# A change to a kernel

A Trainium2 kernel in Tile. Each change is traced through the code before it is run; then its result is given, and at the end why.

## The inputs

From the reference program:

~~~python
D_MODEL = 2048
BATCH = 1
SEQ = 512
DEPTH = 2
DEC_BATCH = 8
DEC_SEQ = 16
PAST_LEN = 256
CHUNK = 64
N_A = DEPTH // 2
N_B = DEPTH - N_A
EXPAND_A = 2
E_A = EXPAND_A * D_MODEL
POOL_WINDOWS = (2, 4, 8, 16)
N_POOL_GROUPS = len(POOL_WINDOWS)
G_A = E_A // N_POOL_GROUPS
POOL_PAD = max(POOL_WINDOWS) - 1
N_HEADS = 16
HEAD_DIM = D_MODEL // N_HEADS
W_B = N_HEADS * HEAD_DIM
Q_BLOCK = 128
EPS = 1e-6
F_BIAS_MEAN = 3.0
kernel_name = 'yoco_pool_fox_streaming_step'
_drawn_inputs = setup_inputs
def setup_inputs(seed: int = 0) -> dict:
    key = jax.random.key(seed)
    ks = jax.random.split(key, 20)
    f32 = jnp.float32
    nrm = lambda k, s: jax.random.normal(k, s, f32)
    return {
        'x_prompt': nrm(ks[0], (BATCH, SEQ, D_MODEL)),
        'x_sample': nrm(ks[1], (DEC_BATCH, DEC_SEQ, D_MODEL)),
        'cache_k': nrm(ks[2], (DEC_BATCH, PAST_LEN, N_HEADS, HEAD_DIM)),
        'cache_v': nrm(ks[3], (DEC_BATCH, PAST_LEN, N_HEADS, HEAD_DIM)),
        'cache_logf': jax.nn.log_sigmoid(F_BIAS_MEAN + nrm(ks[4], (DEC_BATCH, PAST_LEN, N_HEADS))),
        'state_pool': nrm(ks[5], (N_A, DEC_BATCH, POOL_PAD, E_A)),
        'norm_a': 1.0 + 0.02 * nrm(ks[6], (N_A, D_MODEL)),
        'w_in_a': nrm(ks[7], (N_A, D_MODEL, 2 * E_A)) * D_MODEL ** -0.5,
        'w_grp_a': nrm(ks[8], (N_A, N_POOL_GROUPS, G_A, G_A)) * G_A ** -0.5,
        'scale_a': 1.0 + 0.02 * nrm(ks[9], (N_A, E_A)),
        'w_out_a': nrm(ks[10], (N_A, E_A, D_MODEL)) * E_A ** -0.5,
        'norm_kv': 1.0 + 0.02 * nrm(ks[11], (D_MODEL,)),
        'w_kv': nrm(ks[12], (D_MODEL, 2 * W_B + N_HEADS)) * D_MODEL ** -0.5,
        'b_f': F_BIAS_MEAN + 0.1 * nrm(ks[13], (N_HEADS,)),
        'norm_b': 1.0 + 0.02 * nrm(ks[14], (N_B, D_MODEL)),
        'w_in_b': nrm(ks[15], (N_B, D_MODEL, 2 * W_B)) * D_MODEL ** -0.5,
        'w_out_b': nrm(ks[16], (N_B, W_B, D_MODEL)) * W_B ** -0.5,
        'norm_f': 1.0 + 0.02 * nrm(ks[17], (D_MODEL,)),
    }
def setup_inputs(seed=0):
    import zlib
    import numpy as np
    out = dict(_drawn_inputs(seed))
    spreads = {}
    factors = {'cache_logf': 8.6,
     'norm_a': 2.772,
     'scale_a': 5.918,
     'norm_kv': 2.903,
     'norm_b': 8.0,
     'norm_f': 7.971}
    for name, (base, spread) in spreads.items():
        noise = np.random.default_rng([zlib.crc32(name.encode()), seed]).standard_normal(out[name].shape)
        drawn = base * np.exp(spread * noise) if base else spread * noise
        out[name] = __import__('jax').numpy.asarray(drawn.astype(out[name].dtype))
    for name, factor in factors.items():
        out[name] = (out[name] * factor).astype(out[name].dtype)
    return out
~~~

## The kernel

This version passes the check below. Parts that the changes do not touch are left out, as marked.

~~~python
import numpy as np
from contextlib import ExitStack
import concourse.bass as bass
import concourse.tile as tile
from concourse import mybir
from concourse._compat import with_exitstack
from concourse.masks import make_identity
F32 = mybir.dt.float32
F32R = mybir.dt.float32r
AF = mybir.ActivationFunctionType
ALU = mybir.AluOpType
AX = mybir.AxisListType
PSUM = bass.MemoryType.PSUM
DRAM = bass.MemoryType.DRAM
P = 128
D = 2048
KT = D // P
NP = 512
NB = 8
NI = 16
NS = NB * NI
NT = NP + NS
TT = NT // P
HALF = NT // 2
E_A = 4096
G_A = 1024
PAST = 256
H = 16
PAD = 15
EPS = 1e-6
NEG = -1.0e30
SEG = PAD + NI
UW = PAD + NP + NB * SEG
@with_exitstack
def tile_yoco_step(ctx, tc, i, o):
    nc = tc.nc
    dma = nc.sync.dma_start
    store = nc.sync.dma_start
    const = ctx.enter_context(tc.tile_pool(name="const", bufs=1))
    big = ctx.enter_context(tc.tile_pool(name="big", bufs=1))
    wp = ctx.enter_context(tc.tile_pool(name="wp", bufs=1))
    dram = ctx.enter_context(tc.tile_pool(name="dram", bufs=1, space=DRAM))
    def csel(t, view, pattern, op, fill, base, cm):
        nc.gpsimd.affine_select(out=view, in_=view, pattern=pattern, compare_op=op, fill=fill, base=base,
                                channel_multiplier=cm)
    def newton_rsqrt(pool, v, r, shape, tag):
        a = pool.tile(shape, F32, tag=tag, name=tag)
        nc.scalar.activation(a, v, AF.Sqrt)
        nc.vector.reciprocal(r, a)
        nc.vector.tensor_tensor(a, r, r, op=ALU.mult)
        nc.vector.tensor_tensor(a, a, v, op=ALU.mult)
        nc.vector.tensor_scalar(a, a, -0.5, 1.5, op0=ALU.mult, op1=ALU.add)
# ... lines 53 to 60 stand in the diff
    cols = const.tile([P, 80], F32, name="cols")
    na_c, sc_c, nkv_c, nb_c = cols[:, 0:16], cols[:, 16:48], cols[:, 48:64], cols[:, 64:80]
    R = const.tile([P, NT], F32, name="R")
    ps = ctx.enter_context(tc.tile_pool(name="ps", bufs=1, space=PSUM))
    def split(hi, lo, x):
        nc.scalar.activation(hi, x, AF.Copy)
        nc.vector.tensor_tensor(lo, x, hi.bitcast(F32), op=ALU.subtract)
    def wchunk(src, nk, nn, scale=None):
        raw = wp.tile([P, nk, nn], F32, tag="raw", name="raw", bufs=4)
        dma(raw, src)
        if scale is not None:
            nc.vector.tensor_tensor(raw, raw, scale.unsqueeze(2).to_broadcast([P, nk, nn]), op=ALU.mult)
        hi = wp.tile([P, nk, nn], F32R, tag="whi", name="whi", bufs=3)
        lo = wp.tile([P, nk, nn], F32R, tag="wlo", name="wlo", bufs=3)
        split(hi, lo, raw)
        return hi, lo
    def mm3(acc_, wh, wl, xh, xl, first, last):
# ... lines 78 to 89 stand in the diff
    woutb = i["w_out_b"][0].rearrange("(kt p) n -> p kt n", p=P)
    wout = i["w_out_a"][0].rearrange("(kt p) n -> p kt n", p=P)
# ... lines 92 to 97 stand in the diff
            count[0] += 1
            if count[0] % 3 == 0:
                return psa.tile([P, 2, 512], F32, tag="mmx", name="mmx")
            return ps.tile([P, 2, 512], F32, tag="mm", name="mm", bufs=2)
        def load_rows(names, c0):
            rows = pa.tile([96, P], F32, tag="s0", name="rows")
            r0 = 0
            for nm in names:
                v = i[nm] if len(i[nm].shape) == 1 else i[nm][0]
                n = v.shape[0] // P
                dma(rows[r0 : r0 + n, :], v.rearrange("(r c) -> r c", c=P))
                r0 += n
            pc = tbank()
            transpose(pc[:, :r0], rows[:r0, :], r0)
            nc.vector.tensor_copy(cols[:, c0 : c0 + r0], pc[:, :r0])
        xq = [pa.tile([P, 4, TT, 256], F32, tag=t, name="xq") for t in ("dh", "dl")]
        ssq = pa.tile([P, TT, 2], F32, tag="mh", name="ssq", bufs=2)
        def load_eighth(e):
            x = xq[e // 4][:, e % 4]
            cs = slice(e * 256, (e + 1) * 256)
            dma(x[:, 4, :], i["x_sample"].rearrange("b s d -> (b s) d")[:, cs])
# ... lines 119 to 148 stand in the diff
            rs = pa.tile([P, TT], F32, tag="s1", name="rs")
            newton_rsqrt(pa, v, rs, [P, TT], "nr")
            for t in range(TT):
                dg = pa.tile([P, P], F32, tag="us", name="dg")
                nc.vector.tensor_scalar_mul(dg, ident, rs[:, t : t + 1])
# ... lines 154 to 164 stand in the diff
                        kk = 2 * c + k
# ... lines 166 to 195 stand in the diff
                    e0 = 2 * sh - 1
                    nc.vector.tensor_tensor(nx[:, e0:], cur[:, e0:], cur[:, e0 - sh : UW - sh], op=ALU.add)
                    cur, sh = nx, sh * 2
                dd = pa.tile([P, NT], F32, tag="tmp", name="dd")
                nc.vector.tensor_tensor(dd[:, : w - 1], cur[:, PAD : PAD + w - 1], inv[:, : w - 1], op=ALU.mult)
                nc.vector.tensor_tensor(dd[:, : w - 1], dd[:, : w - 1], ub[:, PAD : PAD + w - 1], op=ALU.subtract)
                nc.vector.scalar_tensor_tensor(dd[:, w - 1 : NP], cur[:, PAD + w - 1 : PAD + NP], 1.0 / w,
                                               ub[:, PAD + w - 1 : PAD + NP], op0=ALU.mult, op1=ALU.subtract)
                cseg = cur[:, PAD + NP :].rearrange("p (b s) -> p b s", s=SEG)
# ... lines 205 to 223 stand in the diff
            sg = pa.tile([P, 2, NT], F32, tag="sg", name="sg")
            for b in range(2):
                nc.vector.tensor_tensor(halves(sg[:, b, :]), pp[b][:, :, :HALF], halves(R), op=ALU.mult)
                nc.scalar.activation(sg[:, b, :], sg[:, b, :], AF.Silu)
            return sg
        def y_pair(g, p, sg):
            wg = i["w_grp_a"][0, g].rearrange("(kt p) n -> p kt n", p=P)
            pp = gemm_pair(wg[:, :, p * 2 * P : (p + 1) * 2 * P], 8, lambda k: (d8[0][:, k, :], d8[1][:, k, :]))
            mh = pa.tile([P, 2, NT], F32R, tag="mh", name="mh", bufs=2)
            ml = pa.tile([P, 2, NT], F32R, tag="ml", name="ml", bufs=2)
            for b in range(2):
                t = sg[:, b, :]
                e = g * 8 + p * 2 + b
                nc.vector.scalar_tensor_tensor(halves(t), pp[b][:, :, :HALF], sc_c[:, e : e + 1], halves(t), op0=ALU.mult,
                                               op1=ALU.mult)
                split(mh[:, b, :], ml[:, b, :], t)
            return mh, ml
        def out_pairs(g, p, m, after=None):
            k0 = g * 8 + p * 2
            for c in range(8):
                pp = gemm_pair(wout[:, k0 : k0 + 4, c * 2 * P : (c + 1) * 2 * P], 4,
                               lambda k: (m[k // 2][0][:, k % 2, :], m[k // 2][1][:, k % 2, :]))
                for b in range(2):
                    a = halves(acc[:, 2 * c + b, :])
                    nc.vector.tensor_tensor(a, pp[b][:, :, :HALF], a, op=ALU.add)
# ... lines 249 to 266 stand in the diff
            m = []
            for p in range(4):
                sg = gate_pair(g, p)
                if p == 2:
                    out_pairs(g, 0, m)
                    m = []
                m.append(y_pair(g, p, sg))
            pend = (g, 2, m)
        xh = big.tile([P, KT, NT], F32R, tag="xh", name="xh2")
        xl = big.tile([P, KT, NT], F32R, tag="xl", name="xl2")
        sq = pa.tile([P, NT], F32, tag="s0", name="sq")
        def after(k):
            split(xh[:, k, :], xl[:, k, :], acc[:, k, :])
            s = pa.tile([P, NT], F32, tag="tmp", name="sqk")
            if k == 0:
                nc.scalar.activation(sq, acc[:, k, :], AF.Square)
            else:
                nc.scalar.activation(s, acc[:, k, :], AF.Square)
# ... lines 285 to 296 stand in the diff
        psb = ctx2.enter_context(tc.tile_pool(name="psb", bufs=1, space=PSUM))
        Fq = pb.tile([P, 4, H], F32, name="Fq")
        FqS = pb.tile([P, 2, H], F32, name="FqS")
# ... lines 300 to 325 stand in the diff
                transpose(a[:, j * P : (j + 1) * P], t[:, j * P : (j + 1) * P])
            nc.scalar.activation(n[:, :4, :].rearrange("p t d -> p (t d)"), a, AF.Copy)
            yield
            b = tbank()
            transpose(b[:, :P], t[:, NP:NT])
# ... lines 331 to 338 stand in the diff
            kl = pb.tile([P, NP], F32R, tag="kl", name="kl")
            split(kh, kl, kt[:, :NP])
            return kt, kh, kl
        def v_block(h, kt):
            kn = pb.tile([P, TT, P], F32, tag="kn", name="kn")
            pp = proj(wkv, D + h * P, nkv_c, natural(kt, kn, o["k_prompt"], o["k_sample"], h))
            vt = pb.tile([P, NT], F32, tag="vt", name="vt")
            nc.vector.tensor_tensor(halves(vt), pp[:, :, :HALF], halves(R), op=ALU.mult)
            return vt
        def v_rows(h, vt, v):
            vn = pb.tile([P, TT, P], F32, tag="vn", name="vn")
            yield from natural(vt, vn, o["v_prompt"], o["v_sample"], h)
            vh = pb.tile([P, 3, P], F32R, tag="vh", name="vh")
            vl = pb.tile([P, 3, P], F32R, tag="vl", name="vl")
            split(vh, vl, vn[:, :3, :])
            v.extend((vn, vh, vl))
        def stream_rows(pi):
            for t in range(TT):
                for q in range(4):
                    a = tbank()
                    for j in range(4):
                        transpose(a[:, j * P : (j + 1) * P], acc[:, 4 * q + j, t * P : (t + 1) * P])
                    xr = pi.tile([P, 512], F32, tag="xr", name="xr", bufs=3)
                    nc.scalar.activation(xr, a, AF.Copy)
# ... lines 363 to 368 stand in the diff
            btri = pi.tile([P, NB, NI], F32, name="btri")
            nc.gpsimd.memset(btri, 1.0)
            csel(btri, btri, [[16, NB], [1, NI]], ALU.is_ge, 0.0, 0, -1)
            csel(btri, btri, [[-16, NB], [0, NI]], ALU.is_ge, 0.0, 0, 1)
            bm = pi.tile([P, NB], F32, name="bm")
            nc.gpsimd.memset(bm, 1.0)
            csel(bm, bm, [[-16, NB]], ALU.is_ge, 0.0, 0, 1)
            csel(bm, bm, [[16, NB]], ALU.is_ge, 0.0, 15, -1)
            sel2 = pi.tile([P, 2, 4, 32], F32, name="sel2")
            nc.gpsimd.memset(sel2, 0.0)
            csel(sel2, sel2[:, :, :, :NI], [[-64, 2], [-16, 4], [-1, NI]], ALU.not_equal, 1.0, 0, 1)
            cl = pi.tile([P, 2, NB, H], F32, name="cl")
            for kb in range(2):
                dma(cl[:, kb], i["cache_logf"][:, kb * P : (kb + 1) * P, :].rearrange("b p h -> p b h"))
            cl0, cl1 = (cl[:, kb].rearrange("p b h -> p (b h)") for kb in range(2))
            pcf = tbank()
            nc.tensor.matmul(pcf[:, :P], tri, cl0, start=True, stop=True)
            nc.tensor.matmul(pcf[:, P : 2 * P], ones, cl0, start=True, stop=False)
            nc.tensor.matmul(pcf[:, P : 2 * P], tri, cl1, start=False, stop=True)
            nc.tensor.matmul(pcf[:, 2 * P : 3 * P], ones, cl0, start=True, stop=False)
            nc.tensor.matmul(pcf[:, 2 * P : 3 * P], ones, cl1, start=False, stop=True)
            fc = pi.tile([P, 2, P], F32, name="fc")
            nc.vector.tensor_copy(fc, pcf[:, : 2 * P].rearrange("p (k n) -> p k n", n=P))
            tot = pi.tile([P, NB, H], F32, name="tot")
            nc.vector.tensor_tensor(tot, pcf[:, 2 * P : 3 * P].rearrange("p (b h) -> p b h", h=H),
                                    bm.unsqueeze(2).to_broadcast([P, NB, H]), op=ALU.mult)
            tots = pi.tile([P, H], F32, name="tots")
            nc.vector.tensor_reduce(tots, tot.rearrange("p b h -> p h b"), axis=AX.X, op=ALU.add)
            yield
            pft = tbank()
            for kb in range(2):
                transpose(pft[:, kb * P : (kb + 1) * P], fc[:, kb, :])
            fcs = pi.tile([P, PAST], F32, name="fcs")
            nc.vector.tensor_copy(fcs, pft[:, :PAST])
            dma(scC, fcs)
            yield
            pl = ps.tile([P, 2, 512], F32, tag="mm", name="pl", bufs=2)
            for k in range(KT):
                q = k % 4
                for n in range(2):
                    nc.tensor.matmul(pl[32 * q : 32 * q + 32, n, :HALF], wr[:, k, :], acc[:, k, n * HALF : (n + 1) * HALF],
                                     start=(k < 4), stop=(k >= 12))
            lt = pi.tile([P, NT], F32, name="lt")
            nc.vector.tensor_tensor(halves(lt), pl[:, :, :HALF], halves(R), op=ALU.mult)
            sel = pi.tile([P, H], F32, name="sel")
# ... lines 414 to 416 left out
            yield
            pz = tbank()
            for t in range(TT):
                nc.tensor.matmul(pz[:, t * H : (t + 1) * H], lt[:, t * P : (t + 1) * P], sel, start=True, stop=True)
            bf = pi.tile([P, H], F32, name="bf")
            dma(bf, i["b_f"].partition_broadcast(P))
            NZ = TT * H
            z = pi.tile([P, NZ], F32, name="z")
            nc.vector.tensor_tensor(z.rearrange("p (t h) -> p t h", h=H), pz[:, :NZ].rearrange("p (t h) -> p t h", h=H),
                                    bf.unsqueeze(1).to_broadcast([P, TT, H]), op=ALU.add)
# ... lines 427 to 471 left out
            pq = tbank()
# ... lines 473 to 480 left out
        pk = ctx2.enter_context(tc.tile_pool(name="pk", bufs=1))
# ... lines 482 to 493 left out
        def q_block(h, also=None):
            qt = pk.tile([P, NP], F32, tag="qt", name="qt")
            qs = qss[h % 2]
            pp = proj(winb, h * P, nb_c, also)
            sc = float(P) ** -0.5
            nc.vector.scalar_tensor_tensor(qt[:, :HALF], pp[:, 0, :HALF], sc, R[:, :HALF], op0=ALU.mult, op1=ALU.mult)
            nc.vector.scalar_tensor_tensor(qt[:, HALF:], pp[:, 1, : NP - HALF], sc, R[:, HALF:NP], op0=ALU.mult,
                                           op1=ALU.mult)
            nc.vector.scalar_tensor_tensor(qs[:, :, :NI], pp[:, 1, NP - HALF : HALF].rearrange("p (b s) -> p b s", s=NI), sc,
                                           R[:, NP:].rearrange("p (b s) -> p b s", s=NI), op0=ALU.mult, op1=ALU.mult)
            qh = pk.tile([P, NP], F32R, tag="qh", name="qh")
            ql = pk.tile([P, NP], F32R, tag="ql", name="ql")
            split(qh, ql, qt)
            return qt, qh, ql, qs.rearrange("p b s -> p (b s)")
        def gate_block(h, also=None):
            sg = pb.tile([P, NT], F32, tag="vt", name="sgb")
            pp = proj(winb, D + h * P, nb_c, also)
            nc.vector.tensor_tensor(halves(sg), pp[:, :, :HALF], halves(R), op=ALU.mult)
            nc.scalar.activation(sg, sg, AF.Silu)
            if h == H - 1:
                while work:
                    tick()
            nc.vector.tensor_tensor(og[:, h, :], og[:, h, :], sg, op=ALU.mult)
        def load_sums(h):
            fk = pk.tile([P, NP], F32, tag="fk", name="fk")
            dma(fk, scP[h].partition_broadcast(P))
            fs = pk.tile([P, 2, PAST + NS], F32, tag="fs", name="fs")
            for q in range(4):
                dma(fs[32 * q : 32 * q + 32, :, :PAST],
                    scC.rearrange("(g q h) k -> q h g k", g=2, q=4)[q, h].partition_broadcast(32))
            for g in range(2):
                dma(fs[:, g, PAST:], scN[h].partition_broadcast(P))
            return fk, fs
        def load_keys(h):
            kc = pk.tile([P, 2 * NB, P], F32, tag="kc", name="kc")
            dma(kc, i["cache_k"][:, :, h, :].rearrange("b (k p) d -> p (b k) d", p=P))
            return kc
        def load_values(h):
            vc = pk.tile([P, 2 * NB, P], F32, tag="vc", name="vc")
            dma(vc, i["cache_v"][:, :, h, :].rearrange("b (k p) d -> p (b k) d", p=P))
            return vc
        def attn(h, kt, kh, kl, v, q_, fk, fs, kc, vc):
# ... lines 536 to 553 left out
            def new(t):
# ... lines 555 to 569 left out
                rw = pk.tile([P, 1], F32, tag="rw", name="rw", bufs=2)
                nc.scalar.activation(s, s, AF.Exp, bias=mx, accum_out=rw)
                nc.vector.reciprocal(rw, rw)
                nc.vector.tensor_scalar_mul(s, s, rw)
            def turn_new(t):
                kw = (t + 1) * P
                ts = slice(t * P, kw)
                a = tbank()
                for j in range(t + 1):
                    transpose(a[:, j * P : (j + 1) * P], pr[t][:, j * P : (j + 1) * P])
                n = min(t + 1, 3)
                av = a[:, : n * P].rearrange("p (j q) -> p j q", q=P)
                nc.scalar.activation(pth[:, :n, ts], av, AF.Copy)
                nc.vector.tensor_tensor(ptl[:, :n, ts], av, pth[:, :n, ts].bitcast(F32), op=ALU.subtract)
                if t == 3:
                    nc.scalar.activation(pt3, a[:, 3 * P :], AF.Copy)
            kct = pk.tile([P, NB * P], F32, tag="kct", name="kct")
            turn_keys(kct, 0, 0)
            if h:
                yield
            turn_keys(kct, 0, 1)
            yield
            while not q_:
                yield
            qt, qh, ql, qsf = q_
            s2 = pk2.tile([P, 2, PAST + NS], F32, tag="s2", name="s2")
            pr = [pk2.tile([P, (t + 1) * P], F32, tag=f"p{t}", name="pr") for t in range(4)]
            running(kct, 0)
            new(0)
            yield
            kct = pk.tile([P, NB * P], F32, tag="kct", name="kct")
            turn_keys(kct, 1, 0)
            yield
            turn_keys(kct, 1, 1)
            yield
            new(1)
            yield
            running(kct, 1)
            nc.vector.tensor_tensor(s2[:, :, PAST:], s2[:, :, PAST:], smf, op=ALU.add)
            mx = pk.tile([P, 2], F32, tag="mx2", name="mx2", bufs=2)
            nc.vector.tensor_reduce(mx, s2, axis=AX.X, op=ALU.max, negate=True)
            rw = pk.tile([P, 2], F32, tag="rw2", name="rw2", bufs=2)
            for g in range(2):
                nc.scalar.activation(s2[:, g, :], s2[:, g, :], AF.Exp, bias=mx[:, g : g + 1], accum_out=rw[:, g : g + 1])
# ... lines 614 to 616 left out
            yield
            new(2)
            yield
            new(3)
            yield
            pth = pk2.tile([P, 3, NP], F32R, tag="pth", name="pth")
            ptl = pk2.tile([P, 3, NP], F32R, tag="ptl", name="ptl")
            turn_new(0)
            turn_new(1)
# ... lines 626 to 639 stand in the diff
            po = psb.tile([P, 512], F32, tag="s", name="po", bufs=2)
            for g in range(2):
                for q in range(4):
                    for kb in range(2):
                        nc.tensor.matmul(po[32 * q : 32 * q + 32, g * P : (g + 1) * P], pts[:, g, kb, 32 * q : 32 * q + 32],
                                         vc[:, 2 * (4 * g + q) + kb, :], start=(kb == 0), stop=False)
                nc.tensor.matmul(po[:, g * P : (g + 1) * P], pts[:, g, 2, :], vn[:, 4, :], start=False, stop=True)
                if g == 0:
                    yield
            ob = pk2.tile([P, 2, P], F32, tag="ob", name="ob")
            nc.vector.tensor_copy(ob, po[:, : 2 * P].rearrange("p (g d) -> p g d", g=2))
            yield
            op = psb.tile([P, 512], F32, tag="s", name="op", bufs=2)
            for j in range(3):
                js = slice(j * P, NP)
                nc.tensor.matmul(op[:, js], vh[:, j, :], pth[:, j, js], start=(j == 0), stop=False)
                nc.tensor.matmul(op[:, js], vh[:, j, :], ptl[:, j, js], start=False, stop=False)
                nc.tensor.matmul(op[:, js], vl[:, j, :], pth[:, j, js], start=False, stop=False)
            nc.tensor.matmul(op[:, 3 * P :], vn[:, 3, :], pt3, start=False, stop=True)
            nc.scalar.activation(og[:, h, :NP], op, AF.Copy)
            a = tbank()
            for g in range(2):
                transpose(a[:, g * P : (g + 1) * P], ob[:, g, :])
# ... lines 663 to 717 stand in the diff
        split(oh[:, h, :], ol[:, h, :], og[:, h, :])
    yn = big.tile([P, TT, D], F32, tag="acc", name="yn")
    with tc.tile_pool(name="pc", bufs=1) as pc, tc.tile_pool(name="psc", bufs=1, space=PSUM) as psc:
        nf = pc.tile([P, D], F32, name="nf")
        dma(nf, i["norm_f"].partition_broadcast(P))
        ssq = pc.tile([P, TT, 4], F32, name="ssq")
        def mmx(out, t, wh, wl, k, first, last):
            ts = slice(t * P, (t + 1) * P)
            nc.tensor.matmul(out, oh[:, k, ts], wh, start=first, stop=False)
            nc.tensor.matmul(out, ol[:, k, ts], wh, start=False, stop=False)
            nc.tensor.matmul(out, oh[:, k, ts], wl, start=False, stop=last)
        def rows_done(out, t, n):
            y = yn[:, t, n * 512 : (n + 1) * 512]
            nc.vector.tensor_tensor(y, out, y, op=ALU.add)
            junk = pc.tile([P, 512], F32, tag="junk", name="junk", bufs=2)
            nc.scalar.activation(junk, y, AF.Square, accum_out=ssq[:, t, n : n + 1])
            nc.vector.tensor_tensor(y, y, nf[:, n * 512 : (n + 1) * 512], op=ALU.mult)
        def finish_rows(t):
            v = pc.tile([P, 1], F32, tag="v", name="v", bufs=2)
            nc.vector.tensor_reduce(v, ssq[:, t, :], axis=AX.X, op=ALU.add)
            nc.vector.tensor_scalar(v, v, 1.0 / D, EPS, op0=ALU.mult, op1=ALU.add)
            r = pc.tile([P, 1], F32, tag="r", name="r", bufs=2)
            newton_rsqrt(pc, v, r, [P, 1], "n2")
            dst = o["y_prompt"][0][t * P : (t + 1) * P, :] if t < 4 else o["y_sample"].rearrange("b s d -> (b s) d")
            for q in range(2):
                c = slice(q * 1024, (q + 1) * 1024)
                if q:
                    nc.scalar.activation(yn[:, t, c], yn[:, t, c], AF.Copy, scale=r)
                else:
                    nc.vector.tensor_scalar_mul(yn[:, t, c], yn[:, t, c], r)
                store(dst[:, c], yn[:, t, c])
        for n in range(4):
            cs = slice(n * 512, (n + 1) * 512)
            dma(yn[:, :, cs], xres[:, :, cs])
            u = [ps.tile([P, 2, 512], F32, tag="mm", name="mmf", bufs=2) for _ in range(2)]
            f = psc.tile([P, 512], F32, tag="f", name="f", bufs=2)
            outs = [u[0][:, 0, :], u[0][:, 1, :], u[1][:, 0, :], u[1][:, 1, :], f]
            if n < 3:
                ws = []
                for k in range(H):
                    wh, wl = wchunk(woutb[:, k, cs].unsqueeze(1), 1, 512)
                    if k < H - 2:
                        for t in range(TT):
                            mmx(outs[t], t, wh[:, 0], wl[:, 0], k, k == 0, False)
                    else:
                        ws.append((wh, wl, k))
                for t in range(TT):
                    for wh, wl, k in ws:
                        mmx(outs[t], t, wh[:, 0], wl[:, 0], k, False, k == H - 1)
                    rows_done(outs[t], t, n)
            else:
                fh = pc.tile([P, H, 512], F32R, name="fh")
                fl = pc.tile([P, H, 512], F32R, name="fl")
                for k in range(H):
                    raw = wp.tile([P, 1, 512], F32, tag="raw", name="raw", bufs=4)
                    dma(raw, woutb[:, k, cs].unsqueeze(1))
# ... lines 774 to 800 left out
~~~

## The check

Each version is built for the chip and then run in the instruction-level simulator with its race detector on. The run must end, and the outputs must be finite and agree with the reference within bounds. A version can fail by a data race, a semaphore race, a deadlock, NaN or inf, wrong values, a read of memory that it has not written, or a refusal by the build. The simulator fills memory that was never written with NaN and refuses most reads of bytes that still belong to an earlier tile. Tile gives a tile its slot at its first write; tiles of one tag take their slots in the order in which the code first writes them, while other ready work may be reordered; a deadlock over slots is found when the kernel is built. The race detector takes semaphore waits and drains, with what follows from them, as order. Queue order serves between TensorE's matmuls and transposes, except in the row-tile case below; on another engine it does not order a compute instruction's write after an earlier compute instruction's read, whatever the distance. It also counts as data races, when nothing orders them, two engines on one PSUM bank and 32-partition quadrant, reads included; two matmuls from different row tiles of one tiling mode into one bank and quadrant; and two Pool instructions in which different Q7 cores both read or both write the same 16 partitions, the cores being counted from each operand's start partition. A wait on an engine's compute instruction covers its earlier compute instructions. Most reads of SBUF or PSUM bytes last written under another tensor's name are refused, padding included.

## Change 1, to the kernel above

~~~diff
--- before.py
+++ after.py
@@ -53,8 +53,6 @@
         nc.vector.tensor_tensor(r, r, a, op=ALU.mult)
     ident = const.tile([P, P], F32, name="ident")
     make_identity(nc, ident)
-    ones = const.tile([P, P], F32, name="ones")
-    nc.vector.memset(ones, 1.0)
     inv = const.tile([P, 16], F32, name="inv")
     for t in range(16):
         nc.vector.memset(inv[:, t : t + 1], 1.0 / (t + 1))
@@ -78,12 +76,36 @@
         for w, x, f, l in ((wh, xh, first, False), (wh, xl, False, False), (wl, xh, False, last)):
             for s in range(2):
                 nc.tensor.matmul(acc_[:, s, :HALF], w, x[:, s * HALF : (s + 1) * HALF], start=f, stop=l)
+    work = []
+    def tick():
+        while work:
+            try:
+                next(work[0])
+                return
+            except StopIteration:
+                work.pop(0)
+    def make_ones(pool, tag):
+        t = pool.tile([P, P], F32, tag=tag, name="ones")
+        nc.vector.memset(t, 1.0)
+        return t
     def halves(t):
         return t.rearrange("p (s n) -> p s n", s=2)
     def tbank():
         return ps.tile([P, 512], F32, tag="t", name="tb", bufs=2)
     def transpose(out, x, n=P):
         nc.tensor.transpose(out, x, ident[:n, :n])
+    def proj(src, c0, scale, also=None):
+        pp = ps.tile([P, 2, 512], F32, tag="mm", name="mmb", bufs=2)
+        for c in range(4):
+            wh, wl = wchunk(src[:, 4 * c : 4 * c + 4, c0 : c0 + P], 4, P, scale[:, 4 * c : 4 * c + 4])
+            for k in range(4):
+                kk = 4 * c + k
+                mm3(pp, wh[:, k, :], wl[:, k, :], xh[:, kk, :], xl[:, kk, :], kk == 0, kk == KT - 1)
+                if kk % 2:
+                    if also is not None and kk > 1:
+                        next(also, None)
+                    tick()
+        return pp
     win = i["w_in_a"][0].rearrange("(kt p) n -> p kt n", p=P)
     wkv = i["w_kv"].rearrange("(kt p) n -> p kt n", p=P)
     winb = i["w_in_b"][0].rearrange("(kt p) n -> p kt n", p=P)
@@ -92,6 +114,8 @@
     xh = big.tile([P, KT, NT], F32R, tag="xh", name="xh")
     xl = big.tile([P, KT, NT], F32R, tag="xl", name="xl")
     acc = big.tile([P, KT, NT], F32, tag="acc", name="acc")
+    ordered = ctx.enter_context(ExitStack())
+    ordered.enter_context(tc.manual_schedule(engines={mybir.EngineType.PE}))
     with tc.tile_pool(name="pa", bufs=1) as pa, tc.tile_pool(name="psa", bufs=1, space=PSUM) as psa:
         count = [0]
         def psmm():
@@ -119,30 +143,38 @@
             dma(x[:, :4, :], i["x_prompt"][0].rearrange("(t p) d -> p t d", p=P)[:, :, cs])
             if e == 0:
                 load_rows(("norm_a",), 0)
-            if e == 7:
-                load_rows(("scale_a", "norm_kv", "norm_b"), 16)
+        def turn_eighth(e):
+            x = xq[e // 4][:, e % 4]
             ks = slice(2 * e, 2 * e + 2)
             tp = ps.tile([P, 2, P], F32, tag="t", name="tp", bufs=2)
             for j in range(2):
                 transpose(tp[:, j, :], x[:, 4, j * P : (j + 1) * P])
-            nc.vector.tensor_copy(acc[:, ks, NP:], tp)
             xg = pa.tile([P, 2, P], F32, tag="tmp", name="xg")
             nc.vector.tensor_tensor(xg, tp, na_c[:, ks].unsqueeze(2).to_broadcast([P, 2, P]), op=ALU.mult)
             split(xh[:, ks, NP:], xl[:, ks, NP:], xg)
+            nc.scalar.activation(acc[:, ks, NP:], tp, AF.Copy)
+            yield
             for j in range(2):
                 k = 2 * e + j
-                tp = tbank()
+                if j:
+                    tp = psa.tile([P, 512], F32, tag="mmx", name="tpx")
+                else:
+                    tp = tbank()
                 for t in range(4):
                     transpose(tp[:, t * P : (t + 1) * P], x[:, t, j * P : (j + 1) * P])
                 nc.scalar.activation(xh[:, k, :NP], tp, AF.Copy, scale=na_c[:, k : k + 1])
                 nc.vector.scalar_tensor_tensor(xl[:, k, :NP], tp, na_c[:, k : k + 1], xh[:, k, :NP].bitcast(F32),
                                                op0=ALU.mult, op1=ALU.subtract)
-                nc.vector.tensor_copy(acc[:, k, :NP], tp)
-        def squares(q):
-            for t in range(TT):
-                junk = pa.tile([P, 4, 256], F32, tag="sg", name="junk")
-                nc.scalar.activation(junk, xq[q][:, :, t, :], AF.Square, accum_out=ssq[:, t, q : q + 1])
+                if j:
+                    nc.vector.tensor_copy(acc[:, k, :NP], tp)
+                else:
+                    nc.scalar.activation(acc[:, k, :NP], tp, AF.Copy)
+                yield
+        def squares(q, t):
+            junk = pa.tile([P, 4, 256], F32, tag="sg", name="junk")
+            nc.scalar.activation(junk, xq[q][:, :, t, :], AF.Square, accum_out=ssq[:, t, q : q + 1])
         def norm_rows():
+            ones = make_ones(pa, "s0")
             v = pa.tile([P, TT], F32, tag="st", name="v")
             nc.vector.tensor_reduce(v, ssq, axis=AX.X, op=ALU.add)
             nc.vector.tensor_scalar(v, v, 1.0 / D, EPS, op0=ALU.mult, op1=ALU.add)
@@ -154,11 +186,11 @@
                 pr = tbank()
                 nc.tensor.matmul(pr[:, :P], ones, dg, start=True, stop=True)
                 nc.vector.tensor_copy(R[:, t * P : (t + 1) * P], pr[:, :P])
-        def gemm_pair(src, nkt, xs, hook=None):
+        def gemm_pair(src, nkt, xs, before=None, hook=None):
             pp = [psmm(), psmm()]
             for c in range(nkt // 2):
-                if hook is not None:
-                    hook(c)
+                if before is not None:
+                    before(c)
                 wh, wl = wchunk(src[:, 2 * c : 2 * c + 2, :], 2, 2 * P)
                 for b in range(2):
                     for k in range(2):
@@ -166,30 +198,41 @@
                         xhi, xlo = xs(kk)
                         mm3(pp[b], wh[:, k, b * P : (b + 1) * P], wl[:, k, b * P : (b + 1) * P], xhi, xlo, kk == 0,
                             kk == nkt - 1)
+                        if hook is not None:
+                            hook(c, 2 * b + k)
+                    if hook is None:
+                        tick()
             return pp
         def xs(k):
             return xh[:, k, :], xl[:, k, :]
-        def u_pair(g, p, last, hook=None):
+        def u_pair(g, p, last, before=None, hook=None):
             c0 = g * G_A + p * 2 * P
             w = 2 << g
-            pp = gemm_pair(win[:, :, c0 : c0 + 2 * P], KT, xs, hook)
             st = pa.tile([NB * PAD, 2 * P], F32, tag="st", name="st")
             dma(st, i["state_pool"][0].rearrange("b s e -> (b s) e")[:, c0 : c0 + 2 * P])
-            po = pa.tile([NB * PAD, 2 * P], F32, tag="st", name="po")
+            prev = [None]
+            def states(c):
+                if before is not None:
+                    before(c)
+                if c == 7:
+                    prev[0] = tbank()
+                    for b in range(2):
+                        transpose(prev[0][:, b * P : b * P + NB * PAD], st[:, b * P : (b + 1) * P], NB * PAD)
+            pp = gemm_pair(win[:, :, c0 : c0 + 2 * P], KT, xs, states, hook)
+            us = pa.tile([P, 2, NB * PAD], F32, tag="us", name="us")
             for b in range(2):
                 ub = pa.tile([P, UW], F32, tag="ub", name="ub")
                 seg = ub[:, PAD + NP :].rearrange("p (b s) -> p b s", s=SEG)
                 nc.gpsimd.memset(ub[:, :PAD], 0.0)
-                tp = tbank()
-                transpose(tp[:, : NB * PAD], st[:, b * P : (b + 1) * P], NB * PAD)
-                nc.scalar.activation(seg[:, :, :PAD], tp[:, : NB * PAD].rearrange("p (b s) -> p b s", s=PAD), AF.Copy)
+                nc.scalar.activation(seg[:, :, :PAD], prev[0][:, b * P : b * P + NB * PAD].rearrange("p (b s) -> p b s", s=PAD),
+                                     AF.Copy)
                 nc.vector.tensor_tensor(ub[:, PAD : PAD + HALF], pp[b][:, 0, :HALF], R[:, :HALF], op=ALU.mult)
                 nc.vector.tensor_tensor(ub[:, PAD + HALF : PAD + NP], pp[b][:, 1, : NP - HALF], R[:, HALF:NP],
                                         op=ALU.mult)
                 nc.vector.tensor_tensor(seg[:, :, PAD:], pp[b][:, 1, NP - HALF : HALF].rearrange("p (b s) -> p b s", s=NI),
                                         R[:, NP:].rearrange("p (b s) -> p b s", s=NI), op=ALU.mult)
-                us = pa.tile([P, NB * PAD], F32, tag="us", name="us")
-                nc.vector.tensor_copy(us.rearrange("p (b s) -> p b s", s=PAD), seg[:, :, NI:])
+                nc.scalar.activation(us[:, b, :].rearrange("p (b s) -> p b s", s=PAD), seg[:, :, NI:], AF.Copy)
+                nc.scalar.activation(last[:, 2 * p + b, :], ub[:, NP : NP + PAD], AF.Copy)
                 cur, sh = ub, 1
                 for lv in range(g + 1):
                     nx = pa.tile([P, UW], F32, tag=f"s{lv % 2}", name="sw")
@@ -205,19 +248,28 @@
                 nc.vector.scalar_tensor_tensor(dd[:, NP:].rearrange("p (b s) -> p b s", s=NI), cseg[:, :, PAD:], 1.0 / w,
                                                seg[:, :, PAD:], op0=ALU.mult, op1=ALU.subtract)
                 split(d8[0][:, 2 * p + b, :], d8[1][:, 2 * p + b, :], dd)
+            po = pa.tile([NB * PAD, 2 * P], F32, tag="st", name="po")
+            pq = pa.tile([8 * PAD, P], F32, tag="st", name="pq") if p == 3 else None
+            work.append(pool_rows(g, p, us, last, po, pq))
+        def pool_rows(g, p, us, last, po, pq):
+            c0 = g * G_A + p * 2 * P
+            yield
+            yield
+            for b in range(2):
+                for _ in range(3):
+                    yield
                 tq = tbank()
-                transpose(tq[: NB * PAD, :P], us)
+                transpose(tq[: NB * PAD, :P], us[:, b, :])
                 nc.scalar.activation(po[:, b * P : (b + 1) * P], tq[: NB * PAD, :P], AF.Copy)
-                nc.scalar.activation(last[:, 2 * p + b, :], ub[:, NP : NP + PAD], AF.Copy)
-                if p == 3 and b == 1:
-                    tq = tbank()
-                    transpose(tq[: 8 * PAD, :P], last.rearrange("p n s -> p (n s)"))
-                    pq = pa.tile([8 * PAD, P], F32, tag="us", name="pq")
-                    nc.scalar.activation(pq, tq[: 8 * PAD, :P], AF.Copy)
-                    for n in range(8):
-                        e0 = g * G_A + n * P
-                        store(o["pool_prompt"][0, 0][:, e0 : e0 + P], pq[n * PAD : (n + 1) * PAD, :])
             store(o["pool_sample"][0].rearrange("b s e -> (b s) e")[:, c0 : c0 + 2 * P], po)
+            if p == 3:
+                yield
+                tq = tbank()
+                transpose(tq[: 8 * PAD, :P], last.rearrange("p n s -> p (n s)"))
+                nc.scalar.activation(pq, tq[: 8 * PAD, :P], AF.Copy)
+                for n in range(8):
+                    e0 = g * G_A + n * P
+                    store(o["pool_prompt"][0, 0][:, e0 : e0 + P], pq[n * PAD : (n + 1) * PAD, :])
         def gate_pair(g, p):
             c0 = E_A + g * G_A + p * 2 * P
             pp = gemm_pair(win[:, :, c0 : c0 + 2 * P], KT, xs)
@@ -249,18 +301,33 @@
                     if after is not None:
                         after(2 * c + b)
         d8 = []
+        turns = []
         def start(c):
-            load_eighth(c)
-            if c % 4 == 3:
-                squares(c // 4)
+            if c == 0:
+                load_eighth(0)
+                for _ in turn_eighth(0):
+                    pass
+            if c < 7:
+                load_eighth(c + 1)
+                turns.append(turn_eighth(c + 1))
+            else:
+                load_rows(("scale_a", "norm_kv", "norm_b"), 16)
+            for t in ((), (), (), (0,), (1,), (2,), (3,), (4,))[c]:
+                squares(0, t)
             if c == 7:
+                for t in range(TT):
+                    squares(1, t)
+        def start_turn(c, u):
+            if u < 3 and c < 7:
+                next(turns[-1], None)
+            if c == 7 and u == 3:
                 norm_rows()
                 d8.extend(pa.tile([P, 8, NT], F32R, tag=t, name=t) for t in ("dh", "dl"))
         pend = None
         for g in range(4):
             last = pa.tile([P, 8, PAD], F32, tag="pp", name="last")
             for p in range(4):
-                u_pair(g, p, last, start if g + p == 0 else None)
+                u_pair(g, p, last, *((start, start_turn) if g + p == 0 else ()))
                 if pend is not None:
                     out_pairs(*pend)
                     pend = None
@@ -285,12 +352,18 @@
                 nc.vector.tensor_tensor(sq, sq, s, op=ALU.add)
         out_pairs(*pend, after)
         R = const.tile([P, NT], F32, tag="R", name="R2")
-        v = pa.tile([P, NT], F32, tag="ub", name="v2")
-        for s in range(2):
-            pr = tbank()
-            nc.tensor.matmul(pr[:, :HALF], ones, sq[:, s * HALF : (s + 1) * HALF], start=True, stop=True)
-            nc.vector.tensor_scalar(v[:, s * HALF : (s + 1) * HALF], pr[:, :HALF], 1.0 / D, EPS, op0=ALU.mult, op1=ALU.add)
-        newton_rsqrt(pa, v, R, [P, NT], "s1")
+        def norm_stream():
+            ones = make_ones(pa, "us")
+            v = pa.tile([P, NT], F32, tag="ub", name="v2")
+            yield
+            for s in range(2):
+                pr = tbank()
+                nc.tensor.matmul(pr[:, :HALF], ones, sq[:, s * HALF : (s + 1) * HALF], start=True, stop=True)
+                nc.vector.tensor_scalar(v[:, s * HALF : (s + 1) * HALF], pr[:, :HALF], 1.0 / D, EPS, op0=ALU.mult,
+                                        op1=ALU.add)
+            newton_rsqrt(pa, v, R, [P, NT], "s1")
+        work.append(norm_stream())
+        pk0 = proj(wkv, 0, nkv_c)
     xres = dram.tile([P, TT, D], F32, name="xres")
     with ExitStack() as ctx2:
         pb = ctx2.enter_context(tc.tile_pool(name="pb", bufs=1))
@@ -300,26 +373,6 @@
         scP = dram.tile([H, NP], F32, name="scP")
         scC = dram.tile([P, PAST], F32, name="scC")
         scN = dram.tile([H, NS], F32, name="scN")
-        work = []
-        def tick():
-            while work:
-                try:
-                    next(work[0])
-                    return
-                except StopIteration:
-                    work.pop(0)
-        def proj(src, c0, scale, also=None):
-            pp = ps.tile([P, 2, 512], F32, tag="mm", name="mmb", bufs=2)
-            for c in range(4):
-                wh, wl = wchunk(src[:, 4 * c : 4 * c + 4, c0 : c0 + P], 4, P, scale[:, 4 * c : 4 * c + 4])
-                for k in range(4):
-                    kk = 4 * c + k
-                    mm3(pp, wh[:, k, :], wl[:, k, :], xh[:, kk, :], xl[:, kk, :], kk == 0, kk == KT - 1)
-                    if kk % 2:
-                        if also is not None and kk > 1:
-                            next(also, None)
-                        tick()
-            return pp
         def natural(t, n, p_out, s_out, h):
             a = tbank()
             for j in range(4):
@@ -331,8 +384,9 @@
             nc.scalar.activation(n[:, 4, :], b[:, :P], AF.Copy)
             store(p_out[0, :, h, :].rearrange("(t p) d -> p t d", p=P), n[:, :4, :])
             store(s_out[:, :, h, :].rearrange("b s d -> (b s) d"), n[:, 4, :])
-        def k_block(h):
-            pp = proj(wkv, h * P, nkv_c)
+        def k_block(h, pp=None):
+            if pp is None:
+                pp = proj(wkv, h * P, nkv_c)
             kt = pb.tile([P, NT], F32, tag="kt", name="kt", bufs=2)
             nc.vector.tensor_tensor(halves(kt), pp[:, :, :HALF], halves(R), op=ALU.mult)
             kh = pb.tile([P, NP], F32R, tag="kh", name="kh")
@@ -363,6 +417,7 @@
                     dma(xres[:, t, q * 512 : (q + 1) * 512], xr)
                     yield
         def forget(pi, wr):
+            ones = make_ones(pi, "ones")
             tri = pi.tile([P, P], F32, name="tri")
             nc.gpsimd.memset(tri, 1.0)
             csel(tri, tri, [[1, P]], ALU.is_ge, 0.0, 0, -1)
@@ -626,14 +681,14 @@
             pt3 = pk2.tile([P, P], F32, tag="p0", name="pt3")
             yield
             pts = pk2.tile([P, 2, 3, P], F32, tag="pts", name="pts")
+            turn_new(2)
+            yield
             for g in range(2):
                 a = tbank()
                 for j in range(3):
                     transpose(a[:, j * P : (j + 1) * P], s2[:, g, j * P : (j + 1) * P])
                 nc.scalar.activation(pts[:, g].rearrange("p j n -> p (j n)"), a[:, : 3 * P], AF.Copy)
                 yield
-            turn_new(2)
-            yield
             turn_new(3)
             yield
             vn, vh, vl = v
@@ -663,55 +718,55 @@
             nc.scalar.activation(og[:, h, NP:].rearrange("p (b s) -> p b s", s=NI),
                                  a[:, : 2 * P].rearrange("p (b s) -> p b s", s=32)[:, :, :NI], AF.Copy)
             yield
-        with tc.manual_schedule(engines={mybir.EngineType.PE}):
-            with tc.tile_pool(name="pi", bufs=1) as pi:
-                wr = pi.tile([P, KT, 32], F32, name="wr")
-                nc.gpsimd.memset(wr, 0.0)
-                dma(wr[:, :, :H], wkv[:, :, 2 * D : 2 * D + H])
-                nc.vector.tensor_tensor(wr[:, :, :H], wr[:, :, :H], nkv_c.unsqueeze(2).to_broadcast([P, KT, H]), op=ALU.mult)
-                rows = stream_rows(pi)
-                fg = forget(pi, wr)
-                ks_ = k_block(0)
-                work.append(rows)
-                vt = v_block(0, ks_[0])
-                work.clear()
-                next(fg)
-                next(rows)
-                next(rows)
-                next(fg)
-                next(fg)
+        with tc.tile_pool(name="pi", bufs=1) as pi:
+            wr = pi.tile([P, KT, 32], F32, name="wr")
+            nc.gpsimd.memset(wr, 0.0)
+            dma(wr[:, :, :H], wkv[:, :, 2 * D : 2 * D + H])
+            nc.vector.tensor_tensor(wr[:, :, :H], wr[:, :, :H], nkv_c.unsqueeze(2).to_broadcast([P, KT, H]), op=ALU.mult)
+            rows = stream_rows(pi)
+            fg = forget(pi, wr)
+            ks_ = k_block(0, pk0)
+            work.append(rows)
+            vt = v_block(0, ks_[0])
+            work.clear()
+            next(fg)
+            next(rows)
+            next(rows)
+            next(fg)
+            next(fg)
+            v, q_ = [], []
+            kc, vc = load_keys(0), load_values(0)
+            def both(*gens):
+                for a in gens[0]:
+                    for g in gens[1:]:
+                        next(g, None)
+                    yield
+                for g in gens[1:]:
+                    for a in g:
+                        yield
+            work.append(both(fg, rows))
+            q_.extend(q_block(0, v_rows(0, vt, v)))
+            while work:
+                tick()
+            sums = load_sums(0)
+        pk2 = ctx2.enter_context(tc.tile_pool(name="pk2", bufs=1))
+        og = big.tile([P, H, NT], F32, tag="acc", name="og")
+        for h in range(H):
+            if h:
+                kc, sums = load_keys(h), load_sums(h)
+                ks_ = k_block(h)
+                vt = v_block(h, ks_[0])
                 v, q_ = [], []
-                kc, vc = load_keys(0), load_values(0)
-                def both(*gens):
-                    for a in gens[0]:
-                        for g in gens[1:]:
-                            next(g, None)
-                        yield
-                    for g in gens[1:]:
-                        for a in g:
-                            yield
-                work.append(both(fg, rows))
-                q_.extend(q_block(0, v_rows(0, vt, v)))
-                while work:
-                    tick()
-                sums = load_sums(0)
-            pk2 = ctx2.enter_context(tc.tile_pool(name="pk2", bufs=1))
-            og = big.tile([P, H, NT], F32, tag="acc", name="og")
-            for h in range(H):
-                if h:
-                    kc, sums = load_keys(h), load_sums(h)
-                    ks_ = k_block(h)
-                    vt = v_block(h, ks_[0])
-                    v, q_ = [], []
-                    rows_ = v_rows(h, vt, v)
-                    if h < H - 1:
-                        gate_block(h - 1, rows_)
-                    vc = load_values(h)
-                work.append(attn(h, *ks_, v, q_, *sums, kc, vc))
-                if h:
-                    q_.extend(q_block(h, None if h < H - 1 else rows_))
-            gate_block(H - 2)
-            gate_block(H - 1)
+                rows_ = v_rows(h, vt, v)
+                if h < H - 1:
+                    gate_block(h - 1, rows_)
+                vc = load_values(h)
+            work.append(attn(h, *ks_, v, q_, *sums, kc, vc))
+            if h:
+                q_.extend(q_block(h, None if h < H - 1 else rows_))
+        gate_block(H - 2)
+        gate_block(H - 1)
+    ordered.close()
     oh = big.tile([P, H, NT], F32R, tag="xh", name="oh")
     ol = big.tile([P, H, NT], F32R, tag="xl", name="ol")
     for h in range(H):
~~~

### Trace

1. The hunks in order.
- a. The const `ones` is removed; `make_ones(pool, tag)` is added.
- b. `work`, `tick` and `proj` move to the top level.
- c. `manual_schedule` on PE now opens before pool `pa`.
- d. `load_eighth` is split from the generator `turn_eighth`; odd k uses `psa` tag "mmx"; two `acc` copies move to ScalarE.
- e. `squares(q, t)` works per tile; `norm_rows` takes `ones` under tag "s0".
- f. `gemm_pair` gains `before`, `hook(c, u)` and `tick()`.
- g. `u_pair`: the `st` load comes first, the state transposes move to c == 7, `us` becomes [P, 2, 120], `pq` moves to tag "st", and `pool_rows` is deferred through `work`.
- h. `start` is rewritten and `start_turn` is new.
- i. `norm_stream` (tags "us", "ub", "s1") runs inside `pk0 = proj(wkv, 0, nkv_c)`.
- j. `k_block(h, pp)`; `forget` makes its own `ones`.
- k. `turn_new(2)` moves ahead of the `pts` loop; the tail is dedented.

2. Are `xh` and `xl` written before `mm3` reads them in the first gemm? `start(0)` runs all of `turn_eighth(0)`: k = 0, 1. `turn_eighth` has three segments (sample columns, j = 0, j = 1), and hooks u = 0, 1, 2 of trip c advance `turns[-1]`, eighth c+1. Trip 3 completes k = 8, 9 for trip 4, and trip 6 completes k = 14, 15 for trip 7. `if u < 3 and c < 7` gives exactly three calls.

3. Does "mmx" hold a live accumulator when `tpx` is written? `psmm` returns "mmx" when `count[0] % 3 == 0`. The first gemm has counts 1 and 2, both "mm". `tpx` therefore has the tag alone for trips 0 to 6; the first "mmx" accumulator is count 3, in `u_pair(0, 1)`. The tag stays sized at two banks, so PSUM is mm 4 + t 2 + mmx 2 = 8 banks. ScalarE and VectorE both read `tp`, under the framework's same-bank serialisation of two engines within one tile.

4. Are the squares complete and fed? `squares(0, t)` runs at c = 3..7 for t = 0..4 and reads eighths 0..3; eighth 3 is loaded at c = 2. `squares(1, t)` at c = 7 reads eighths 4..7; eighth 7 is loaded at c = 6. All ten `ssq` entries are written before `norm_rows` at (7, 3). `d8` reuses "dh" and "dl" and is first written after the gemm, when every reader of `xq` has been issued.

5. Tag "st" in the first `u_pair`. It has one slot. `st` is now written first, and `v` of `norm_rows` shares the tag. The readers of `st` are the transposes in `states(7)`, issued before trip 7's matmuls; `v` is written at hook (7, 3), after them. `po` is written later, in `pool_rows`. The order st, v, po has each release ahead of the next write. Tag "s0" runs `rows` (c = 0), `rows` (c = 7, transposed at once), `ones`, then `nx`. Tag "t" has two slots: `prev[0]` holds one until the ScalarE copies after the gemm, and the five `pr` tiles of `norm_rows` cycle through the other, each released by a VectorE copy. No cycle forms here.

6. Tag "st" in the second `u_pair`, (0, 1). Code order:
- `u_pair(0, 0)` ends with the `tile()` call for `po` and `work.append(pool_rows(...))`. A generator issues nothing yet, so `po` is unwritten.
- `u_pair(0, 1)` opens with `dma(st, ...)`: st1 is written.
- `gemm_pair` ticks twice per trip. `pool_rows` has 2 + 3 yields, so tick 6 (c = 2, b = 1) issues the first `transpose(tq..., us[:, b, :])` and the first write of `po`. Tick 9 (c = 4, b = 0) issues the second pair and the store.
- The readers of st1 are issued at c == 7.

The slot is given at first write, and the first writes of one tag follow code order. So st1 takes the single slot before po0, although po0's `tile()` call came first. The pool is `bufs=1` and no printed `tag="st"` call names more. Then po0's write needs st1's release, which needs the PE transposes at c == 7.

7. Can PE reach c == 7 without `po` being written? PE is under `manual_schedule`, opened in hunk c; this step takes it as fixing PE to code order. The builder's exact handling is not printed. The PE order is tqA (tick 6), matmuls, tqB (tick 9), matmuls, then `prev[0] = tbank()` with its transposes at c == 7. Tag "t" has `bufs=2`. The earlier `prev[0]` and `pr` tiles are released by then, so tqA and tqB take both slots. Each is released only by `nc.scalar.activation(po[:, b * P : (b + 1) * P], tq..., AF.Copy)`. That copy is the write of `po`, which needs "st". `prev[0]` is a third "t" tile, written after tqA and tqB in code order, and needs one of their slots.

The cycle: transposes into `prev[0]` need a "t" slot; the slot needs the `po` copy; the `po` copy needs "st"; "st" needs st1 read by those same transposes. The argument uses only per-tag write order and slot counts, so it holds even if PE were free to reorder. ScalarE may run its other ready work around the blocked copies, which does not break the cycle. A deadlock over slots is found at build.

8. The same pattern recurs at (0, 2) and (0, 3). For p = 3, `pool_rows` drains in `gate_pair` or `out_pairs`, with `po` stored before `pq` is written, and that order is sound. Tag "us": the next `us` is written after the gemm, past tick 9, so the deferred reads are covered.

9. `norm_stream` in `proj`. Ticks fall at odd kk. Tick 1 writes `ones`, tick 2 issues both matmuls on `sq` and `newton_rsqrt` into R2, and the generator ends. All `pa` work is issued before the pool closes. `pk0` lives in the outer pool `ps` and is read against R2 in `k_block(0, pk0)`; `v_block` takes another "mm" slot of the two. `nkv_c` was written at c = 7 of the first gemm.

10. `forget` writes its `ones` before `pcf`; whether any omitted line outside `forget` uses `ones` is not printed. `turn_new(2)` reads `pr[2]`, written in `new(2)` earlier, and writes `pth` and `ptl`; the yield count is unchanged.

11. Weighing. Steps 2 to 5 and 8 to 10 close on their lines. Steps 6 and 7 give a slot cycle over "st" and "t" in `u_pair(0, 1)` that follows from write order on every schedule, and it arises at build, before any race or value check. The residual doubt is how the builder treats slots in a manually scheduled region. The forecast is a deadlock.

Verdict before the run: it deadlocks (chance of passing: 17 in 100).

### Result

The version deadlocked.

~~~text
DeadlockException: Deadlock detected!
Tile ub_943 (needed by I-944, InstMemset from kernel.py::226) is waiting for a slot of tag 'ub' (without tag= or offset=, a tile's tag is its name) of pool 'pa' (bufs=1); all of that tag's slots are held by ub_926.
Tile po_670 (needed by I-767, InstActivation from kernel.py::263) is waiting for a slot of tag 'st' of pool 'pa' (bufs=1); all of that tag's slots are held by st_671.
Tile tb_892 (needed by I-893, InstMatmult from kernel.py::96) is waiting for a slot of tag 't' of pool 'ps' (bufs=2); all of that tag's slots are held by tb_765, tb_816.
Tile whi_1027 (needed by I-1029, InstActivation from kernel.py::64) is waiting for a slot of tag 'whi' (without tag= or offset=, a tile's tag is its name) of pool 'wp' (bufs=3); all of that tag's slots are held by whi_897, whi_967, whi_997.
Tile raw_1152 (needed by I-1153, InstDMACopy from kernel.py::68) is waiting for a slot of tag 'raw' (without tag= or offset=, a tile's tag is its name) of pool 'wp' (bufs=4); all of that tag's slots are held by raw_1025, raw_1058, raw_1088, raw_1122.
If the tiles on a line above must be live at the same time, raise bufs= for their tag or give some of them another tag.
  line 852, in kernel: with tile.TileContext(nc) as tc:
~~~

## Trying a fix

Steps 6 and 7 found this fault: `po_670` waits in "st" behind `st_671`; the copy I-767 would free `tb_765`, and with `tb_816` that blocks `tb_892`, the state-transpose bank. Loading `st` after the deferred `po` store cures it without another 1,024-byte slot.

~~~diff
--- before.py
+++ after.py
@@ -210,9 +210,10 @@
             w = 2 << g
             st = pa.tile([NB * PAD, 2 * P], F32, tag="st", name="st")
-            dma(st, i["state_pool"][0].rearrange("b s e -> (b s) e")[:, c0 : c0 + 2 * P])
             prev = [None]
             def states(c):
                 if before is not None:
                     before(c)
+                if c == 5:
+                    dma(st, i["state_pool"][0].rearrange("b s e -> (b s) e")[:, c0 : c0 + 2 * P])
                 if c == 7:
                     prev[0] = tbank()
~~~

Ten ticks precede trip 5, and `pool_rows` stores `po` at tick 9, so "st" is written in the order po, st, and st is read at trip 7. In the first pair `v` still follows at (7, 3). For p = 3 both `po` and `pq` finish during `gate_pair`. No tile or byte is added. What remains is a fault that the build stop hid, such as a race or a memory bound in a later phase. Chance of passing: 82 in 100.

The patched version passed the check.

The pass confirms that the cycle over "st" and "t" is gone and that no second fault stopped the check; the patched version was not run on a chip. The patch cures the fault for the check. It gives up one part of the change: the load of `st` now stands at `c == 5`, two trips ahead of its transposes, no longer ahead of the whole gemm. The one edit serves every pair.

## Why change 1 failed

The deciding rule is the check's: a slot is given at first write, and tiles of one tag are first written in code order. In the kernel before the change, `po` also used "st". It was written before the next `st`, and only one blocked `tq` stood ahead of the last reader of `st`, which left a "t" slot free.

On a chip. The build stops while the instructions are being ordered, so no program exists and nothing reaches a chip.

The trace in hindsight. Steps 6 and 7 decided it. Their counts hold: tick 6 at c = 2, b = 1, and tick 9 at c = 4, b = 0.

Step 5 is false in "The order st, v, po": the write order is st, v, the next `st`, then `po`, as step 6 found. Step 8 is false in offering `out_pairs` ("drains in `gate_pair` or `out_pairs`"): `pend` is None after p = 0, so for p = 3 it drains in `gate_pair` alone.

Step 7 guessed at `manual_schedule`; the message settles step 11's doubt, since slots are still awaited there. Step 10 left uses of `ones` in left-out lines open, and the patched version built and passed with the const `ones` gone.

To carry over. When a change defers a tile's first write into a generator or callback, list the first writes of its tag again in issue order. Where the earlier holders fill all the slots of the tag, check that the release of a slot does not itself wait for the deferred write, whether directly or through a slot of another tag that only that write can free.
